# A change to a kernel

A Trainium2 kernel in Tile. Each change is traced through the code before it is run; then its result is given, and at the end why.

## The inputs

From the reference program:

~~~python
D_MODEL = 1024
BATCH = 1
SEQ = 512
DEPTH = 2
HEAD_DIM = 64
SC_WIDTH = 512
SC_TAPS = 3
DA_HEADS = 8
DA_WIDTH = DA_HEADS * HEAD_DIM
DA_PAIRS = ((128, 1), (512, 4), (2048, 16))
CC_WIDTH = 512
CC_TAPS = 31
SB_HEADS = 8
SB_WIDTH = SB_HEADS * HEAD_DIM
BLOCK_Q = 128
D_FF = 2816
FFN_TAPS = 3
REL_BUCKETS = 32
REL_MAX_DIST = 2048
EPS = 1e-6
N_EVEN = (DEPTH + 1) // 2
N_ODD = DEPTH // 2
EVEN_IN = 3 * SC_WIDTH + 3 * DA_WIDTH
EVEN_MIX = SC_WIDTH + DA_WIDTH
ODD_IN = 2 * CC_WIDTH + 3 * SB_WIDTH
ODD_MIX = CC_WIDTH + SB_WIDTH
kernel_name = "hybrid_shortconv_dilated_conformer_stickbreak"
_drawn_inputs = setup_inputs
def setup_inputs(seed: int = 0) -> dict:
    key = jax.random.key(seed)
    ks = jax.random.split(key, 20)
    nrm = lambda k, shape, scale: jax.random.normal(k, shape, jnp.float32) * scale
    return {
        "x": nrm(ks[0], (BATCH, SEQ, D_MODEL), 1.0),
        "norm_g": 1.0 + nrm(ks[1], (DEPTH, 4, D_MODEL), 0.05),
        "rel_bias": nrm(ks[2], (REL_BUCKETS, DA_HEADS), 0.5),
        "w_in_even": nrm(ks[3], (N_EVEN, D_MODEL, EVEN_IN), D_MODEL ** -0.5),
        "w_out_even": nrm(ks[4], (N_EVEN, EVEN_MIX, D_MODEL), EVEN_MIX ** -0.5),
        "w_sc": nrm(ks[5], (N_EVEN, SC_TAPS, SC_WIDTH), SC_TAPS ** -0.5),
        "w_in_odd": nrm(ks[6], (N_ODD, D_MODEL, ODD_IN), D_MODEL ** -0.5),
        "w_out_odd": nrm(ks[7], (N_ODD, ODD_MIX, D_MODEL), ODD_MIX ** -0.5),
        "w_cc": nrm(ks[8], (N_ODD, CC_TAPS, CC_WIDTH), CC_TAPS ** -0.5),
        "b_cc": nrm(ks[9], (N_ODD, CC_WIDTH), 0.02),
        "ln_cc_g": 1.0 + nrm(ks[10], (N_ODD, CC_WIDTH), 0.05),
        "ln_cc_b": nrm(ks[11], (N_ODD, CC_WIDTH), 0.02),
        "w_up": nrm(ks[12], (DEPTH, D_MODEL, 2 * D_FF), D_MODEL ** -0.5),
        "w_ffn_conv": nrm(ks[13], (DEPTH, FFN_TAPS, D_FF), FFN_TAPS ** -0.5),
        "b_ffn_conv": nrm(ks[14], (DEPTH, D_FF), 0.02),
        "w_down": nrm(ks[15], (DEPTH, D_FF, D_MODEL), D_FF ** -0.5),
    }
def setup_inputs(seed=0):
    import zlib
    import numpy as np
    out = dict(_drawn_inputs(seed))
    spreads = {}
    factors = {'b_cc': 3.66, 'ln_cc_b': 7.483, 'b_ffn_conv': 3.616}
    for name, (base, spread) in spreads.items():
        noise = np.random.default_rng([zlib.crc32(name.encode()), seed]).standard_normal(out[name].shape)
        drawn = base * np.exp(spread * noise) if base else spread * noise
        out[name] = __import__('jax').numpy.asarray(drawn.astype(out[name].dtype))
    for name, factor in factors.items():
        out[name] = (out[name] * factor).astype(out[name].dtype)
    return out
~~~

## The kernel

This version passes the check below.

~~~python
import math
from contextlib import ExitStack
import concourse.bass as bass
import concourse.tile as tile
from concourse import mybir
from concourse.masks import make_identity
from concourse._compat import with_exitstack
F32 = mybir.dt.float32
F32R = mybir.dt.float32r
BF16 = mybir.dt.bfloat16
AF = mybir.ActivationFunctionType
ALU = mybir.AluOpType
PSUM = bass.MemoryType.PSUM
DRAM = bass.MemoryType.DRAM
P = 128
S = 512
NT = S // P
D = 1024
KD = D // P
DFF = 2816
NF = DFF // P
ROUNDS = ((0, 8), (8, 7), (15, 7))
NH = 8
HD = 64
EPS = 1e-6
NEG = -1e30
TW = 640
NB_T4 = 25
NB_T2 = 7
NB_RBC = 2
NB_WR = 4
NB_WH = 6
NWARM = 10
NG = 2
NPART = 3
LN_AT = (("a", 7, 1), ("b", 7, 1), ("b", 7, 3), ("o", 15), ("o", 21))
C_AT = 1
Q_EVEN = (2, 1.5, 1.5, 1.5, 1.5, 1.5, 1.5, 1.4)
Q_ODD = (3.5, 3, 2, 1, 1, 1, 1, 1)
PRE_FILL = 6
POOL_CONV = (1, 3)
NB_CP = 2
O_PRE = ("g1", "a1", "q0", "k0")
O_LATE = ("g0", "a0")
O_FIRST = ("c1", "q0", "c0", "c3")
O_FILL = ("v", "q1", "c2", "q2", "q3")
PART_K = ((4, 5), (6,))
W_STEP = (0.0, 0.0)
POOL_W = (0.0, 0.5)
W_PRE = (1.0, 0.55)
W_UNIT = (2.0, 2.2)
MANUAL = {mybir.EngineType.PE}
VO_NG = 0
VO_SC = VO_NG + 64
VO_CC = VO_SC + 12
VO_BCC = VO_CC + 124
VO_LNG = VO_BCC + 4
VO_LNB = VO_LNG + 4
VO_FC = VO_LNB + 4
VO_FB = VO_FC + 132
VW = VO_FB + 44
def o_col(n):
    return {"a": 0, "g": 4, "q": 8, "k": 12}[n[0]] + int(n[1])
@with_exitstack
def trunk_kernel(ctx, tc, xT, vecs, relb, onehot, lnc, maskb,
                 w1e, wve, woe, w1o, wvo, woo, wup, wd0, wd1, wd2, outT):
    nc = tc.nc
    wdn = (wd0, wd1, wd2)
    cpool = ctx.enter_context(tc.tile_pool(name="cpool", bufs=1))
    wpool = ctx.enter_context(tc.tile_pool(name="wpool", bufs=1))
    big = ctx.enter_context(tc.tile_pool(name="big", bufs=1))
    tmp = ctx.enter_context(tc.tile_pool(name="tmp", bufs=1))
    sml = ctx.enter_context(tc.tile_pool(name="sml", bufs=4))
    psd = ctx.enter_context(tc.tile_pool(name="psd", bufs=1, space=PSUM))
    dram = ctx.enter_context(tc.tile_pool(name="dram", bufs=1, space=DRAM))
    cnt = [0]
    last_v = [None]
    last_a = [None]
    due_w = [0.0, 0.0]
    def nm(s):
        cnt[0] += 1
        return f"{s}{cnt[0]}"
    def T4(shape=(P, 2, S), dt=F32R, n="t4"):
        return big.tile(list(shape), dt, tag="t4", name=nm(n), bufs=NB_T4)
    def T2(n="t2", shape=(P, S), dt=F32):
        return tmp.tile(list(shape), dt, tag="t2", name=nm(n), bufs=NB_T2)
    def PB(n="ps"):
        return psd.tile([P, S], F32, tag="ps", name=nm(n), bufs=8)
    def SM(n, w=NT):
        return sml.tile([P, w], F32, tag=n, name=nm(n))
    def vc(i):
        return vec[:, i:i + 1]
    HV = ((0, 0, S // 2), (1, S // 2, S))
    warm = cpool.tile([P, S], BF16, name="warm")
    nc.gpsimd.memset(warm, 0.0)
    wps = PB("warm")
    for _ in range(NWARM):
        nc.tensor.matmul(wps, warm[:, 0:P], warm, start=True, stop=True)
    vec = cpool.tile([P, VW], F32, name="vec")
    nc.scalar.dma_start(vec, vecs)
    x_t = [cpool.tile([P, S], F32, name=f"x{k}") for k in range(KD)]
    def load_x(ks):
        for k in ks:
            nc.sync.dma_start(x_t[k], xT[k])
    ident = cpool.tile([P, P], F32, name="ident")
    make_identity(nc, ident)
    identb = cpool.tile([P, P], BF16, name="identb")
    nc.vector.tensor_copy(identb, ident)
    onesd = cpool.tile([P, 1], F32, name="onesd")
    nc.vector.memset(onesd, 1.0 / D)
    onesc = cpool.tile([P, 1], F32, name="onesc")
    nc.vector.memset(onesc, 1.0 / 512)
    mhalf = cpool.tile([P, NT], F32, name="mhalf")
    nc.vector.memset(mhalf, -0.5)
    rb_sb = cpool.tile([32, NH], F32, name="rb_sb")
    nc.gpsimd.dma_start(rb_sb, relb)
    oh_sb = T4((32, TW), F32, "oh")
    nc.gpsimd.dma_start(oh_sb, onehot)
    lc_sb = T4((1, TW), F32, "lc")
    nc.gpsimd.dma_start(lc_sb, lnc)
    one8 = cpool.tile([1, NH], F32, name="one8")
    nc.vector.memset(one8, 1.0)
    mk_sb = cpool.tile([P, P], BF16, name="mk_sb")
    mk_f = T2("mkf", (P, P))
    nc.gpsimd.dma_start(mk_f, maskb)
    nc.vector.tensor_copy(mk_sb, mk_f)
    def wsplit(raw, wh, wl, sl):
        last_a[0] = nc.scalar.copy(wh[:, sl], raw[:, sl]).ins
        due_w[0] += due_w[1]
        if due_w[0] >= 1:
            due_w[0] -= 1
            nc.gpsimd.tensor_tensor(wl[:, sl], raw[:, sl], wh[:, sl].bitcast(F32), op=ALU.subtract)
        else:
            last_v[0] = nc.vector.tensor_tensor(wl[:, sl], raw[:, sl], wh[:, sl].bitcast(F32),
                                                op=ALU.subtract).ins
    def walloc(n):
        raw = wpool.tile([P, n], F32, tag="wr", name=nm("wr"), bufs=NB_WR)
        wh = wpool.tile([P, n], F32R, tag="wh", name=nm("wh"), bufs=NB_WH)
        wl = wpool.tile([P, n], F32R, tag="wl", name=nm("wl"), bufs=NB_WH)
        return raw, wh, wl
    def wchunk(src, n):
        raw, wh, wl = walloc(n)
        nc.sync.dma_start(raw, src)
        wsplit(raw, wh, wl, slice(0, n))
        return wh, wl
    def kview(w):
        return w.rearrange("p (k c) -> p k c", c=P)
    def wtile(src, nk):
        wh, wl = wchunk(src, nk * P)
        return kview(wh), kview(wl)
    def mm3(ps, ah, al, bh, bl, first, last):
        nc.tensor.matmul(ps, ah, bh, start=first, stop=False)
        nc.tensor.matmul(ps, ah, bl, start=False, stop=False)
        nc.tensor.matmul(ps, al, bh, start=False, stop=last)
    def kstep(ps, w, k, r, first, last, c0=0, c1=S):
        mm3(ps[:, c0:c1], w[0][:, k], w[1][:, k], r[:, 0, c0:c1], r[:, 1, c0:c1], first, last)
    def mm_tile(ps, w, rhs, nk, c0=0, c1=S):
        for k in range(nk):
            kstep(ps, w, k, rhs[k], k == 0, k == nk - 1, c0, c1)
    def split(dst_h, dst_l, src):
        last_a[0] = nc.scalar.copy(dst_h, src).ins
        last_v[0] = nc.vector.tensor_tensor(dst_l, src, dst_h.bitcast(F32), op=ALU.subtract).ins
    def col_sum(accs, ones, t0=0, t1=NT):
        ps = PB("st")
        for t in range(t0, t1):
            for i, a in enumerate(accs):
                nc.tensor.matmul(ps[:, t:t + 1], a[:, t * P:(t + 1) * P], ones,
                                 start=(i == 0), stop=(i == len(accs) - 1))
        return ps
    def rsq(col, ps, t0=0, t1=NT):
        c0 = SM("c0")
        nc.vector.tensor_scalar(c0[:, t0:t1], ps[:, t0:t1], EPS, None, ALU.add)
        nc.gpsimd.tensor_tensor(col[:, t0:t1], c0[:, t0:t1], mhalf[:, t0:t1], ALU.pow)
    def bcast(col, t0=0, t1=NT):
        ps = PB("bc")
        for t in range(t0, t1):
            nc.tensor.matmul(ps[:, t * P:(t + 1) * P], col[:, t:t + 1].broadcast_to([P, P]), ident,
                             start=True, stop=True)
        return ps
    def ng(l, i, k):
        return vc(VO_NG + (l * 4 + i) * KD + k)
    def RBC():
        return tmp.tile([P, S], F32, tag="rbc", name=nm("rbc"), bufs=NB_RBC)
    class Norm:
        def __init__(self):
            self.us = [T4(n="u") for _ in range(KD)]
            self.col = SM("col")
            self.bc = RBC()
    def make_u(nr, l, i, k, c0, c1):
        g, u, x = ng(l, i, k), nr.us[k], x_t[k]
        nc.scalar.activation(u[:, 0, c0:c1], x[:, c0:c1], AF.Copy, scale=g)
        nc.vector.scalar_tensor_tensor(u[:, 1, c0:c1], x[:, c0:c1], g, u[:, 0, c0:c1].bitcast(F32),
                                       op0=ALU.mult, op1=ALU.subtract)
    def sqadd(acc, y, k, c0, c1):
        if k == 0:
            nc.scalar.activation(acc[:, c0:c1], y[:, c0:c1], AF.Square)
            return None
        sq = T2("sq")
        nc.scalar.activation(sq[:, c0:c1], y[:, c0:c1], AF.Square)
        nc.vector.tensor_tensor(acc[:, c0:c1], acc[:, c0:c1], sq[:, c0:c1], op=ALU.add)
    def first_stats(nr):
        acc = T2("acc")
        for k in range(KD):
            if k == 0:
                nc.gpsimd.tensor_tensor(acc, x_t[k], x_t[k], op=ALU.mult)
            else:
                sq = T2("sq")
                nc.gpsimd.tensor_tensor(sq, x_t[k], x_t[k], op=ALU.mult)
                nc.gpsimd.tensor_tensor(acc, acc, sq, op=ALU.add)
        r = Stage(nr.col, [acc], onesd, None, nr.bc)
        nr.late = (r.sums, r.cast)
    def first_group(srcs):
        nr = Norm()
        ws = [walloc(KD * P) for _ in srcs]
        hs = (slice(0, KD * P // 2), slice(KD * P // 2, KD * P))
        order = [("x", 0), ("w", 0), ("w", 1), ("x", 1), ("w", 2), ("w", 3), ("x", 2), ("x", 3)]
        for what, i in order:
            if what == "x":
                load_x([i])
                make_u(nr, 0, 0, i, 0, S)
            else:
                nc.sync.dma_start(ws[i][0][:, hs[0]], srcs[i][:, hs[0]])
                wsplit(*ws[i], hs[0])
        for i in range(4):
            nc.sync.dma_start(ws[i][0][:, hs[1]], srcs[i][:, hs[1]])
            load_x([4 + i])
            wsplit(*ws[i], hs[1])
            make_u(nr, 0, 0, 4 + i, 0, S)
        pss = [PB("sg") for _ in srcs]
        group(pss, [(kview(w[1]), kview(w[2])) for w in ws], nr, None)
        first_stats(nr)
        return nr, pss
    def half_x(l, i_post, ys, bc, hv, nr, nxt):
        _, c0, c1 = HV[hv]
        for k in range(KD):
            y, x = ys[k], x_t[k]
            nc.vector.scalar_tensor_tensor(y[:, c0:c1], y[:, c0:c1], ng(l, i_post, k), bc[:, c0:c1],
                                           op0=ALU.mult, op1=ALU.mult)
            nc.gpsimd.tensor_tensor(x[:, c0:c1], x[:, c0:c1], y[:, c0:c1], op=ALU.add)
            if nxt:
                make_u(nr, nxt[0], nxt[1], k, c0, c1)
            else:
                nc.sync.dma_start(outT[k][:, c0:c1], x[:, c0:c1])
    class Stage:
        def __init__(self, col, accs, ones, hv, bc=None):
            self.col, self.accs, self.ones, self.bc = col, accs, ones, bc
            self.t = (0, NT) if hv is None else (HV[hv][1] // P, HV[hv][2] // P)
        def sums(self):
            rsq(self.col, col_sum(self.accs, self.ones, *self.t), *self.t)
        def cast(self):
            pb = bcast(self.col, *self.t)
            if self.bc is not None:
                sl = slice(self.t[0] * P, self.t[1] * P)
                nc.scalar.copy(self.bc[:, sl], pb[:, sl])
            return pb
    def xsq(acc, hv):
        for k in range(KD):
            sqadd(acc, x_t[k], k, *HV[hv][1:])
    def transition(l, i_post, ys, post_half, nxt, srcs):
        ws = [wtile(s, KD) for s in srcs]
        col = SM("pcol")
        nr, acc = Norm(), T2("acc")
        pss = [PB("sg") for _ in srcs]
        box = {}
        a0 = post_half(0, None)
        s0 = Stage(col, a0, onesd, 0)
        a1 = post_half(1, s0.sums)
        s1 = Stage(col, a1, onesd, 1)
        bc0 = s0.cast()
        half_x(l, i_post, ys, bc0, 0, nr, nxt)
        r0, r1 = Stage(nr.col, [acc], onesd, 0, nr.bc), Stage(nr.col, [acc], onesd, 1, nr.bc)
        def second():
            half_x(l, i_post, ys, s1.cast(), 1, nr, nxt)
            xsq(acc, 0)
        group(pss, ws, nr, 0, {1: s1.sums, 4: second})
        group(pss, ws, nr, 1, {4: r0.sums, 7: r0.cast})
        xsq(acc, 1)
        nr.late = (r1.sums, r1.cast)
        return nr, pss
    def finish(l, i_post, ys, post_half):
        col = SM("pcol")
        s0 = Stage(col, post_half(0, None), onesd, 0)
        s1 = Stage(col, post_half(1, s0.sums), onesd, 1)
        half_x(l, i_post, ys, s0.cast(), 0, None, None)
        s1.sums()
        half_x(l, i_post, ys, s1.cast(), 1, None, None)
    def group(pss, ws, nr, hv, hooks={}):
        c0, c1 = (0, S) if hv is None else HV[hv][1:]
        for k in range(KD):
            if k in hooks:
                hooks[k]()
            for ps, w in zip(pss, ws):
                kstep(ps, w, k, nr.us[k], k == 0, k == KD - 1, c0, c1)
    def ytiles():
        ts = [T4((P, 2, S), F32, "y") for _ in range(KD // 2)]
        return [ts[k // 2][:, k % 2] for k in range(KD)]
    def last_proj(wsrc, rhs, nk, evac, ys):
        acc = T2("acc")
        for m in range(KD - NG):
            w = wtile(wsrc[m], nk)
            ps = PB("pp")
            mm_tile(ps, w, rhs, nk)
            evac(m, ps, 0, S)
            sqadd(acc, ys[m], m, 0, S)
        ws = [wtile(wsrc[m], nk) for m in range(KD - NG, KD)]
        pss = [PB("pp") for _ in range(NG)]
        def half(hv, hook):
            _, c0, c1 = HV[hv]
            for i in range(NG):
                mm_tile(pss[i], ws[i], rhs, nk, c0, c1)
                if i == 0 and hook:
                    hook()
                m = KD - NG + i
                evac(m, pss[i], c0, c1)
                if i < NG - 1:
                    sqadd(acc, ys[m], m, c0, c1)
                else:
                    sq = T2("sq")
                    nc.scalar.activation(sq[:, c0:c1], ys[m][:, c0:c1], AF.Square)
                    last = sq
            return [acc, last]
        return half
    def ffn_tile(l, j, pg, pu, bc):
        cw = [vc(VO_FC + (l * NF + j) * 3 + q) for q in range(3)]
        gs = T2("gs")
        nc.vector.tensor_tensor(gs, pg, bc, op=ALU.mult)
        c = T2("c")
        nc.scalar.activation(c, gs, AF.Identity, bias=vc(VO_FB + l * NF + j), scale=cw[2])
        nc.vector.scalar_tensor_tensor(c[:, 1:S], gs[:, 0:S - 1], cw[1], c[:, 1:S],
                                       op0=ALU.mult, op1=ALU.add)
        nc.vector.scalar_tensor_tensor(c[:, 2:S], gs[:, 0:S - 2], cw[0], c[:, 2:S],
                                       op0=ALU.mult, op1=ALU.add)
        nc.scalar.activation(c, c, AF.Silu)
        nc.gpsimd.tensor_tensor(c, c, bc, op=ALU.mult)
        f = T2("f")
        nc.vector.tensor_tensor(f, pu, c, op=ALU.mult)
        a = T4(n="act")
        split(a[:, 0], a[:, 1], f)
        return a
    def ffn(l, nr, pre, ys):
        def up(j, hooks=(None, None)):
            pg, pu = PB("pg"), PB("pu")
            mm_tile(pg, wtile(wup[l, j], KD), nr.us, KD)
            if hooks[0]:
                hooks[0]()
            mm_tile(pu, wtile(wup[l, NF + j], KD), nr.us, KD)
            if hooks[1]:
                hooks[1]()
            return pg, pu
        for r, (j0, nj) in enumerate(ROUNDS):
            acts = []
            for j in range(j0, j0 + nj):
                if j < 2:
                    if j == 0:
                        third = up(2, nr.late)
                    pg, pu = pre[2 * j], pre[2 * j + 1]
                elif j == 2:
                    pg, pu = third
                else:
                    pg, pu = up(j)
                acts.append(ffn_tile(l, j, pg, pu, nr.bc))
            if r < 2:
                for m in range(KD):
                    ps = PB("pp")
                    mm_tile(ps, wtile(wdn[r][l, m], nj), acts, nj)
                    if r == 0:
                        nc.scalar.copy(ys[m], ps)
                    else:
                        nc.vector.tensor_tensor(ys[m], ys[m], ps, op=ALU.add)
        def evac(m, ps, c0, c1):
            nc.vector.tensor_tensor(ys[m][:, c0:c1], ys[m][:, c0:c1], ps[:, c0:c1], op=ALU.add)
        return last_proj(wdn[2][l], acts, ROUNDS[2][1], evac, ys)
    def copy_evac(ys):
        def evac(m, ps, c0, c1):
            nc.scalar.copy(ys[m][:, c0:c1], ps[:, c0:c1])
        return evac
    def proj_steps(src, us, out):
        w = wtile(src, KD)
        ps = PB("pj")
        for k in range(KD):
            kstep(ps, w, k, us[k], k == 0, k == KD - 1)
            yield
        out(ps)
    def v_steps(src, us, col, vs):
        pss = [PB("pv") for _ in range(NT)]
        for q in range(4):
            wh, wl = wchunk(src[q], 1024)
            wh = wh.rearrange("p (k c) -> p k c", c=512)
            wl = wl.rearrange("p (k c) -> p k c", c=512)
            for kk in range(2):
                k = 2 * q + kk
                for t in range(NT):
                    sl = slice(t * P, (t + 1) * P)
                    mm3(pss[t], us[k][:, 0, sl], us[k][:, 1, sl], wh[:, kk], wl[:, kk],
                        k == 0, k == KD - 1)
                    yield
        for t in range(NT):
            v = T4((P, NH, 2, HD), F32R, "v")
            pv = pss[t].rearrange("p (h d) -> p h d", d=HD)
            nc.scalar.activation(v[:, :, 0], pv, AF.Copy, scale=col[:, t:t + 1])
            nc.vector.scalar_tensor_tensor(v[:, :, 1], pv, col[:, t:t + 1], v[:, :, 0].bitcast(F32),
                                           op0=ALU.mult, op1=ALU.subtract)
            vs.append(v.rearrange("p h a d -> p h (a d)"))
    def run_all(g):
        for _ in g:
            pass
    class Filler:
        def __init__(self, tick=None):
            self.q, self.cur, self.tick = [], None, tick
        def add(self, g):
            self.q.append(g)
        def take(self, n):
            while n > 0:
                if self.cur is None:
                    if not self.q:
                        return
                    self.cur = self.q.pop(0)
                try:
                    next(self.cur)
                    n -= 1
                    if self.tick:
                        self.tick()
                except StopIteration:
                    self.cur = None
        def drain(self):
            self.take(1 << 30)
    def qk_evac(ps, bc, scale, dst):
        o = T4(n="qk")
        if bc is None:
            split(o[:, 0], o[:, 1], ps)
        else:
            t = T2("qk")
            if scale is None:
                nc.vector.tensor_tensor(t, ps, bc, op=ALU.mult)
            else:
                nc.vector.scalar_tensor_tensor(t, ps, scale, bc, op0=ALU.mult, op1=ALU.mult)
            split(o[:, 0], o[:, 1], t)
        dst.append(o)
    def PT():
        a, b, c = T4(n="pt"), T4(n="pt"), T4((P, 2, 2, S // 2), n="pt")
        return (a, b), c
    def pt_split(pts, ps, i):
        isl = slice(i * P, (i + 1) * P)
        m = min(i + 1, 2)
        v = ps[:, 0:m * P].rearrange("p (j t) -> p j t", t=P)
        split(pts[0][0][:, 0:m, isl], pts[0][1][:, 0:m, isl], v)
        if i >= 2:
            m = i - 1
            v = ps[:, 2 * P:(i + 1) * P].rearrange("p (j t) -> p j t", t=P)
            csl = slice((i - 2) * P, (i - 1) * P)
            split(pts[1][:, 0, 0:m, csl], pts[1][:, 1, 0:m, csl], v)
    def pt_rhs(pts, j, a):
        if j < 2:
            return pts[0][a][:, j, j * P:S]
        return pts[1][:, a, j - 2, (j - 2) * P:S // 2]
    def attention(steps_a, vs, filler, quota, qks, mix, lag=2, hooks={}):
        pend = []
        state = {}
        def do_b():
            h, i, L = pend.pop(0)
            n = (i + 1) * P
            if i == 0:
                state[h] = PT()
            ps = PB("tp")
            for j in range(i + 1):
                nc.tensor.transpose(out=ps[:, j * P:(j + 1) * P], in_=L[:, j * P:(j + 1) * P], identity=ident)
            pt_split(state[h], ps, i)
        def do_c(h):
            pts = state.pop(h)
            pr, par = divmod(h, 2)
            po = PB("po")
            for j in range(NT):
                for a in range(2):
                    nc.tensor.matmul(po[:, j * P:S], vs[j][:, h], pt_rhs(pts, j, a),
                                     start=(j == 0 and a == 0), stop=(j == NT - 1 and a == 1))
            if par == 0:
                state["y", pr] = T2("yt")
            yt = state["y", pr]
            lo = T2("pvlo")
            nc.scalar.copy(lo[0:HD], po[HD:P])
            nc.vector.tensor_tensor(yt[par * HD:(par + 1) * HD], po[0:HD], lo[0:HD], op=ALU.add)
            if par == 1:
                y = T4(n="yb")
                split(y[:, 0], y[:, 1], yt)
                mix[4 + pr] = y
        seq = []
        units = [(h, i) for h in range(NH) for i in range(NT)]
        for n, (h, i) in enumerate(units):
            seq.append(("a", h, i))
            if n >= lag:
                ph, pi = units[n - lag]
                seq.append(("b", ph, pi))
                if pi == C_AT and ph > 0:
                    seq.append(("c", ph - 1, 0))
        for ph, pi in units[-lag:]:
            seq.append(("b", ph, pi))
        seq.append(("c", NH - 1, 0))
        for op, h, i in seq:
            if (op, h, i) in hooks:
                hooks[op, h, i]()
            if op == "a":
                if h % 2 == 0 and i == 0 and h > 0:
                    while len(qks[h // 2]) < 2:
                        filler.take(1)
                pend.append((h, i, steps_a(h, i, *qks[h // 2])))
            elif op == "b":
                do_b()
            else:
                if h == 0:
                    while len(vs) < NT:
                        filler.take(1)
                do_c(h)
            state["f"] = state.get("f", 0.0) + quota(h, op)
            n = int(state["f"])
            state["f"] -= n
            filler.take(n)
    def mixer_even(nr, pre):
        us, col, bc = nr.us, nr.col, nr.bc
        mix = [None] * KD
        vs = []
        qks = [[] for _ in range(NH // 2)]
        def qk(pr):
            yield from proj_steps(w1e[12 + pr], us, lambda ps: qk_evac(ps, bc, 0.125, qks[pr]))
            yield from proj_steps(w1e[16 + pr], us, lambda ps: qk_evac(ps, bc, None, qks[pr]))
        g = qk(1)
        for hook in nr.late:
            for _ in range(KD // 2):
                next(g)
            hook()
        run_all(g)
        fl = Filler()
        fl.add(v_steps(wve, us, col, vs))
        qk_evac(pre[0], bc, 0.125, qks[0])
        qk_evac(pre[1], bc, None, qks[0])
        zb = dram.tile([NH, P, TW], F32, name="zb")
        zr = dram.tile([NH, TW], F32, name="zr")
        fr = T4((NH, TW), F32, "fr")
        for c0, cn in ((0, 512), (512, TW - 512)):
            ps = PB("fb")
            nc.tensor.matmul(ps[0:NH, 0:cn], rb_sb, oh_sb[:, c0:c0 + cn], start=True, stop=False)
            nc.tensor.matmul(ps[0:NH, 0:cn], one8, lc_sb[:, c0:c0 + cn], start=False, stop=True)
            nc.scalar.copy(fr[:, c0:c0 + cn], ps[0:NH, 0:cn])
        nc.gpsimd.dma_start(zr, fr)
        zs = []
        def load_z(h):
            nc.gpsimd.dma_start(zb[h], zr[h:h + 1].broadcast_to([P, TW]))
            if h % 2 == 0:
                load_z.t = T4((P, 2, S), F32, "zt")
            src = zb[h].rearrange("p w -> (p w)")[P - 1:P - 1 + P * (TW - 1)]
            src = src.rearrange("(p w) -> p w", w=TW - 1)[:, 0:S]
            nc.gpsimd.dma_start(load_z.t[:, h % 2], src)
            zs.append(load_z.t[:, h % 2])
        for h in range(4):
            load_z(h)
        fl.drain()
        def sc(j, given=None):
            st = {}
            def put(name):
                def f(ps):
                    if name == "gb":
                        c = st["c"]
                        nc.gpsimd.tensor_tensor(c, c, bc, op=ALU.mult)
                        ff = T2("scf")
                        nc.vector.tensor_tensor(ff, ps, c, op=ALU.mult)
                        y = T4(n="ya")
                        split(y[:, 0], y[:, 1], ff)
                        mix[j] = y
                        return
                    t = T2(name)
                    nc.vector.tensor_tensor(t, ps, bc, op=ALU.mult)
                    st[name] = t
                    if name == "xa":
                        gc = st["gc"]
                        nc.gpsimd.tensor_tensor(t, t, gc, op=ALU.mult)
                        cw = [vc(VO_SC + j * 3 + q) for q in range(3)]
                        c = T2("scc")
                        nc.scalar.activation(c, t, AF.Copy, scale=cw[2])
                        nc.vector.scalar_tensor_tensor(c[:, 1:S], t[:, 0:S - 1], cw[1], c[:, 1:S],
                                                       op0=ALU.mult, op1=ALU.add)
                        nc.vector.scalar_tensor_tensor(c[:, 2:S], t[:, 0:S - 2], cw[0], c[:, 2:S],
                                                       op0=ALU.mult, op1=ALU.add)
                        st["c"] = c
                return f
            if given:
                put("gc")(given[0])
                put("xa")(given[1])
            else:
                yield from proj_steps(w1e[4 + j], us, put("gc"))
                yield from proj_steps(w1e[8 + j], us, put("xa"))
            yield from proj_steps(w1e[j], us, put("gb"))
        fl.add(sc(0, pre[2:4]))
        for g in (qk(2), sc(1), qk(3), sc(2), sc(3)):
            fl.add(g)
        def step_a(h, i, q, k):
            if i == 0:
                if h >= 2 and h + 2 < NH:
                    load_z(h + 2)
                step_a.mx, step_a.nmx, step_a.den, step_a.rden = SM("mx"), SM("nmx"), SM("den"), SM("rden")
            mx, nmx, den, rden = step_a.mx, step_a.nmx, step_a.den, step_a.rden
            rs = slice((h % 2) * HD, (h % 2 + 1) * HD)
            n = (i + 1) * P
            isl = slice(i * P, n)
            ps = PB("s")
            mm3(ps[:, 0:n], q[rs, 0, isl], q[rs, 1, isl], k[rs, 0, 0:n], k[rs, 1, 0:n], True, True)
            L = T2("L")
            nc.vector.tensor_tensor_reduce(
                out=L[:, 0:n], in0=ps[:, 0:n], in1=zs[h][:, S - n:S], scale=1.0, scalar=-3e38,
                op0=ALU.add, op1=ALU.max, accum_out=mx[:, i:i + 1])
            nc.vector.tensor_scalar(nmx[:, i:i + 1], mx[:, i:i + 1], -1.0, None, ALU.mult)
            nc.scalar.activation(L[:, 0:n], L[:, 0:n], AF.Exp, bias=nmx[:, i:i + 1],
                                 accum_out=den[:, i:i + 1])
            nc.vector.reciprocal(rden[:, i:i + 1], den[:, i:i + 1])
            nc.vector.tensor_scalar(L[:, 0:n], L[:, 0:n], rden[:, i:i + 1], None, ALU.mult)
            return L
        attention(step_a, vs, fl, lambda h, op: Q_EVEN[h], qks, mix)
        fl.drain()
        return mix
    def mixer_odd(nr, pre):
        us, col, bc = nr.us, nr.col, nr.bc
        mix = [None] * KD
        vs = []
        qks = [[] for _ in range(NH // 2)]
        banks = dict(zip(O_PRE, pre))
        def src(n):
            return w1o[o_col(n)]
        def proj(n):
            if n in banks:
                return
            w = wtile(src(n), KD)
            ps = PB("pj")
            for k in range(KD):
                kstep(ps, w, k, us[k], k == 0, k == KD - 1)
                yield
            banks[n] = ps
        for n, hook in zip(O_LATE, nr.late):
            run_all(proj(n))
            hook()
        ones = tmp.tile([P, S], F32, tag="rbc", name="ones", bufs=NB_RBC)
        nc.gpsimd.memset(ones, 1.0)
        scol, ncol = SM("scol"), SM("ncol")
        nc.vector.tensor_scalar(scol, col, 0.125, None, ALU.mult)
        nc.vector.tensor_scalar(ncol, col, -0.125, None, ALU.mult)
        gps = [T4((P, 2, S), F32, "gp") for _ in range(2)]
        ats = [T4((P, 2, S), F32, "ca") for _ in range(2)]
        gp = [gps[j // 2][:, j % 2] for j in range(4)]
        accs = [ats[j // 2][:, j % 2] for j in range(4)]
        def glu(j, pg, pa):
            sg = T2("sg")
            nc.vector.tensor_tensor(sg, pg, bc, op=ALU.mult)
            nc.scalar.activation(sg, sg, AF.Sigmoid)
            g, acc = gp[j], accs[j]
            nc.vector.tensor_tensor(g, pa, bc, op=ALU.mult)
            nc.gpsimd.tensor_tensor(g, g, sg, op=ALU.mult)
            def cw(q):
                return vc(VO_CC + j * 31 + q)
            if j in POOL_CONV:
                aops.extend(conv_act(acc, g, cw, j))
            else:
                ops.extend(conv(acc, g, cw, j))
        def conv(out, g, cw, j):
            box = []
            def tap0():
                box.append(PB("cv"))
                nc.vector.tensor_scalar(box[0], g, cw(30), vc(VO_BCC + j), ALU.mult, ALU.add)
            def tap(d):
                return lambda: nc.vector.scalar_tensor_tensor(
                    box[0][:, d:S], g[:, 0:S - d], cw(30 - d), box[0][:, d:S],
                    op0=ALU.mult, op1=ALU.add)
            return [tap0] + [tap(d) for d in range(1, 31)] + [lambda: nc.vector.tensor_copy(out, box[0])]
        def conv_act(acc, g, cw, j):
            def tap0():
                nc.scalar.activation(acc, g, AF.Identity, bias=vc(VO_BCC + j), scale=cw(30))
            def tap(d):
                def f():
                    pr = tmp.tile([P, S], F32, tag="cp", name=nm("cp"), bufs=NB_CP)
                    nc.scalar.activation(pr[:, 0:S - d], g[:, 0:S - d], AF.Copy, scale=cw(30 - d))
                    nc.gpsimd.tensor_tensor(acc[:, d:S], acc[:, d:S], pr[:, 0:S - d], op=ALU.add)
                return f
            return [tap0] + [tap(d) for d in range(1, 31)]
        ops, aops = [], []
        due = [0.0, 0.0]
        def weave(n):
            for i, (q, after) in enumerate(((ops, last_v), (aops, last_a))):
                due[i] += n[i]
                while due[i] >= 1 and q:
                    due[i] -= 1
                    with tc.issue_after(after[0]):
                        q.pop(0)()
        def ga(j):
            yield from proj(f"g{j}")
            yield from proj(f"a{j}")
            glu(j, banks[f"g{j}"], banks[f"a{j}"])
        def qk(pr):
            for n, b in ((f"q{pr}", None), (f"k{pr}", bc)):
                yield from proj(n)
                qk_evac(banks[n], b, None, qks[pr])
        def item(n):
            if n == "v":
                return v_steps(wvo, us, col, vs)
            return (ga if n[0] == "c" else qk)(int(n[1]))
        due_w[1] = POOL_W[0]
        for n in O_FIRST:
            for _ in item(n):
                weave(W_PRE)
        due_w[1] = POOL_W[1]
        fl = Filler(lambda: weave(W_STEP))
        for n in O_FILL:
            fl.add(item(n))
        def step_a(h, i, q, k):
            rs = slice((h % 2) * HD, (h % 2 + 1) * HD)
            n = (i + 1) * P
            isl = slice(i * P, n)
            ps = PB("z")
            mm3(ps[:, 0:n], q[rs, 0, isl], q[rs, 1, isl], k[rs, 0, 0:n], k[rs, 1, 0:n], True, False)
            nc.tensor.matmul(ps[:, isl], identb, mk_sb, start=False, stop=True)
            b, g = T2("b"), ps
            nc.scalar.activation(b[:, 0:n], ps[:, 0:n], AF.Sigmoid, scale=scol[:, i:i + 1])
            last_a[0] = nc.scalar.activation(g[:, 0:n], ps[:, 0:n], AF.Sigmoid, scale=ncol[:, i:i + 1]).ins
            r = g[:, 0:n][:, ::-1]
            nc.vector.tensor_tensor_scan(r, r, ones[:, 0:n], 1.0, ALU.mult, ALU.mult)
            last_v[0] = nc.vector.tensor_tensor(b[:, 0:n - 1], b[:, 0:n - 1], g[:, 1:n], op=ALU.mult).ins
            weave(W_UNIT)
            return b
        def quota(h, op):
            return Q_ODD[h]
        pss, wts = [], []
        def parts():
            wts.extend(wtile(woo[m], KD) for m in range(NPART))
            pss.extend(PB("pp") for m in range(NPART))
            for ks in PART_K:
                for m in range(NPART):
                    for k in ks:
                        while mix[k] is None:
                            yield
                        kstep(pss[m], wts[m], k, mix[k], k == 4, False)
                        yield
        fl.add(parts())
        def total(ts, n):
            t = T2(n)
            nc.vector.tensor_tensor(t, ts[0], ts[1], op=ALU.add)
            nc.vector.tensor_tensor(t, t, ts[2], op=ALU.add)
            nc.vector.tensor_tensor(t, t, ts[3], op=ALU.add)
            return t
        st = {}
        def ln0():
            weave((1000, 1000))
            st["a"] = total(accs, "asum")
        def ln1():
            ms = col_sum([st["a"]], onesc)
            st["m"] = SM("mcol")
            nc.vector.tensor_copy(st["m"], ms[:, 0:NT])
        def ln2():
            mbc = bcast(st["m"])
            sqs = []
            for j in range(4):
                nc.vector.tensor_tensor(accs[j], accs[j], mbc, op=ALU.subtract)
                sq = T2("lsq")
                nc.scalar.activation(sq, accs[j], AF.Square)
                sqs.append(sq)
            st["q"] = total(sqs, "qsum")
        def ln3():
            st["r"] = SM("rcol")
            rsq(st["r"], col_sum([st["q"]], onesc))
        def ln4():
            rbc = bcast(st["r"])
            for j in range(4):
                nc.vector.tensor_tensor(accs[j], accs[j], rbc, op=ALU.mult)
                f = T2("lnf")
                nc.scalar.activation(f, accs[j], AF.Silu, bias=vc(VO_LNB + j), scale=vc(VO_LNG + j))
                y = T4(n="yc")
                split(y[:, 0], y[:, 1], f)
                mix[j] = y
        fl.take(PRE_FILL)
        hooks = dict(zip(LN_AT, (ln0, ln1, ln2, ln3, ln4)))
        attention(step_a, vs, fl, quota, qks, mix, hooks=hooks)
        fl.drain()
        due_w[1] = 0.0
        return mix, pss, wts, hooks
    def out_odd(mix, pss, wts, hooks, ys):
        acc = T2("acc")
        seen = {m: {k for ks in PART_K for k in ks} for m in range(NPART)}
        count = [0]
        def step(m, k):
            if ("o", count[0]) in hooks:
                hooks["o", count[0]]()
            count[0] += 1
            if m == len(pss):
                wts.append(wtile(woo[m], KD))
                pss.append(PB("pp"))
            done = seen.setdefault(m, set())
            if k not in done:
                done.add(k)
                kstep(pss[m], wts[m], k, mix[k], len(done) == 1, len(done) == KD)
        n = KD - NG
        for m in range(n):
            for k in (4, 5, 6):
                step(m, k)
        for m in range(n):
            step(m, 7)
        for m in range(n):
            for k in range(4):
                step(m, k)
            nc.scalar.copy(ys[m], pss[m])
            sqadd(acc, ys[m], m, 0, S)
        ws = [wtile(woo[m], KD) for m in range(KD - NG, KD)]
        pl = [PB("pp") for _ in range(NG)]
        def half(hv, hook):
            _, c0, c1 = HV[hv]
            for i in range(NG):
                m = KD - NG + i
                mm_tile(pl[i], ws[i], mix, KD, c0, c1)
                if i == 0 and hook:
                    hook()
                nc.scalar.copy(ys[m][:, c0:c1], pl[i][:, c0:c1])
                if i < NG - 1:
                    sqadd(acc, ys[m], m, c0, c1)
                else:
                    last = T2("sq")
                    nc.scalar.activation(last[:, c0:c1], ys[m][:, c0:c1], AF.Square)
            return [acc, last]
        return half
    def ffn_srcs(l):
        return [wup[l, 0], wup[l, NF], wup[l, 1], wup[l, NF + 1]]
    ctx.enter_context(tc.manual_schedule(engines=MANUAL))
    with tc.manual_schedule(engines={mybir.EngineType.Activation, mybir.EngineType.DVE}):
        nr, pre = first_group([w1e[m] for m in (12, 16, 4, 8)])
    for l in range(2):
        if l == 0:
            mix = mixer_even(nr, pre)
            ys = ytiles()
            half = last_proj(woe, mix, KD, copy_evac(ys), ys)
        else:
            res = mixer_odd(nr, pre)
            ys = ytiles()
            half = out_odd(*res, ys)
        nr, pre = transition(l, 1, ys, half, (l, 2), ffn_srcs(l))
        ys = ytiles()
        half = ffn(l, nr, pre, ys)
        if l == 0:
            nr, pre = transition(l, 3, ys, half, (1, 0), [w1o[o_col(n)] for n in O_PRE])
        else:
            finish(l, 3, ys, half)
def _consts():
    import numpy as np
    w = np.arange(TW)
    d = 511 - w
    dd = np.maximum(d, 1).astype(np.float32)
    big = 16 + (np.log(dd / np.float32(16)) / np.float32(math.log(2048 / 16)) * np.float32(16)).astype(np.int32)
    b = np.where(d < 16, d, np.minimum(big, 31))
    onehot = np.zeros((32, TW), np.float32)
    lnc = np.full((1, TW), NEG, np.float32)
    for i in range(TW):
        if d[i] >= 0:
            onehot[b[i], i] = 1.0
            c = int(d[i] <= 128) + int(d[i] % 4 == 0) + int(d[i] % 16 == 0)
            if c:
                lnc[0, i] = math.log(c)
    r = np.arange(P)
    mask = np.where(r[:, None] <= r[None, :], NEG, 0.0).astype(np.float32)
    return onehot, lnc, mask
def _layout(inputs):
    import numpy as np
    def f(n):
        return np.asarray(inputs[n])
    def mblk(w, k=P):
        kk, m = w.shape[0] // P, w.shape[1] // P
        return w.reshape(kk, P, m, P).transpose(2, 1, 0, 3).reshape(m, P, kk * P)
    def vblk(w):
        return w.reshape(4, 2, P, 512).transpose(0, 2, 1, 3).reshape(4, P, 1024)
    def chan(v):
        return v.reshape(v.shape[0], -1, P).transpose(2, 1, 0)
    a = {}
    a["xT"] = f("x")[0].T.reshape(KD, P, S)
    parts = [f("norm_g").reshape(8 * KD, P).T]
    parts.append(chan(f("w_sc")[0]).reshape(P, -1))
    parts.append(chan(f("w_cc")[0]).reshape(P, -1))
    for n in ("b_cc", "ln_cc_g", "ln_cc_b"):
        parts.append(f(n).reshape(4, P).T)
    parts.append(np.concatenate([chan(f("w_ffn_conv")[l]).reshape(P, -1) for l in range(2)], 1))
    parts.append(f("b_ffn_conv").reshape(2 * NF, P).T)
    a["vecs"] = np.concatenate(parts, 1)
    a["relb"] = f("rel_bias")
    a["onehot"], a["lnc"], a["maskb"] = _consts()
    we = f("w_in_even")[0]
    a["w1e"] = mblk(we[:, :2560])
    a["wve"] = vblk(we[:, 2560:])
    a["woe"] = mblk(f("w_out_even")[0])
    wo = f("w_in_odd")[0]
    a["w1o"] = mblk(wo[:, :2048])
    a["wvo"] = vblk(wo[:, 2048:])
    a["woo"] = mblk(f("w_out_odd")[0])
    wu = f("w_up")
    a["wup"] = np.stack([mblk(wu[l]) for l in range(2)])
    wd = f("w_down")
    for r, (j0, nj) in enumerate(ROUNDS):
        a[f"wd{r}"] = np.stack([mblk(wd[l][j0 * P:(j0 + nj) * P]) for l in range(2)])
    return {n: np.ascontiguousarray(v) for n, v in a.items()}
_ORDER = ["xT", "vecs", "relb", "onehot", "lnc", "maskb", "w1e", "wve", "woe", "w1o", "wvo",
          "woo", "wup", "wd0", "wd1", "wd2"]
def kernel(**inputs):
    import numpy as _np
    import concourse.bacc as _bacc
    import concourse.tile as _tile
    from concourse import mybir as _mybir
    from concourse.bass_utils import run_bass_kernel_spmd as _run
    lay = _layout(inputs)
    nc = _bacc.Bacc("TRN2", target_bir_lowering=False, num_devices=1)
    arrays, args = {}, []
    for name in _ORDER:
        arr = lay[name]
        arrays[f"in_{name}_dram"] = arr
        args.append(nc.dram_tensor(f"in_{name}_dram", arr.shape, _mybir.dt.from_np(arr.dtype),
                                   kind="ExternalInput").ap())
    args.append(nc.dram_tensor("outT_dram", (KD, P, S), F32, kind="ExternalOutput").ap())
    with _tile.TileContext(nc) as tc:
        trunk_kernel(tc, *args)
    r = _run(nc, [arrays], core_ids=[0])
    got = r.results[0]["outT_dram"].reshape(D, S).T
    return _np.ascontiguousarray(got)[None]
~~~

## The check

Each version is built for the chip and then run in the instruction-level simulator with its race detector on. The run must end, and the outputs must be finite and agree with the reference within bounds. A version can fail by a data race, a semaphore race, a deadlock, NaN or inf, wrong values, a read of memory that it has not written, or a refusal by the build. The simulator fills memory that was never written with NaN and refuses most reads of bytes that still belong to an earlier tile. Tile gives a tile its slot at its first write; tiles of one tag take their slots in the order in which the code first writes them, while other ready work may be reordered; a deadlock over slots is found when the kernel is built.

## Change 1, to the kernel above

~~~diff
--- before.py
+++ after.py
@@ -46,6 +46,8 @@
 O_FILL = ("v", "q1", "c2", "q2", "q3")
 PART_K = ((4, 5), (6,))
 W_STEP = (0.0, 0.0)
+LOOK = 2
+O_MANUAL = {mybir.EngineType.Activation, mybir.EngineType.DVE, mybir.EngineType.Pool}
 POOL_W = (0.0, 0.5)
 W_PRE = (1.0, 0.55)
 W_UNIT = (2.0, 2.2)
@@ -381,12 +383,10 @@
             kstep(ps, w, k, us[k], k == 0, k == KD - 1)
             yield
         out(ps)
-    def v_steps(src, us, col, vs):
+    def v_steps(get, us, col, vs):
         pss = [PB("pv") for _ in range(NT)]
         for q in range(4):
-            wh, wl = wchunk(src[q], 1024)
-            wh = wh.rearrange("p (k c) -> p k c", c=512)
-            wl = wl.rearrange("p (k c) -> p k c", c=512)
+            wh, wl = (w.rearrange("p (a b) c -> p a (b c)", b=4) for w in get(q))
             for kk in range(2):
                 k = 2 * q + kk
                 for t in range(NT):
@@ -529,7 +529,7 @@
             hook()
         run_all(g)
         fl = Filler()
-        fl.add(v_steps(wve, us, col, vs))
+        fl.add(v_steps(lambda q: wtile(wve[q], KD), us, col, vs))
         qk_evac(pre[0], bc, 0.125, qks[0])
         qk_evac(pre[1], bc, None, qks[0])
         zb = dram.tile([NH, P, TW], F32, name="zb")
@@ -626,12 +626,24 @@
         def proj(n):
             if n in banks:
                 return
-            w = wtile(src(n), KD)
+            w = wget(n)
             ps = PB("pj")
             for k in range(KD):
                 kstep(ps, w, k, us[k], k == 0, k == KD - 1)
                 yield
             banks[n] = ps
+        names = list(O_LATE)
+        for n in O_FIRST + O_FILL:
+            names += {"v": ["v0", "v1", "v2", "v3"], "c": ["g" + n[1:], "a" + n[1:]],
+                      "q": [n, "k" + n[1:]]}[n[0]]
+        names = [n for i, n in enumerate(names) if n not in O_PRE and n not in names[:i]]
+        names += [f"o{m}" for m in range(KD - NG)]
+        wready = {}
+        def wget(n):
+            while names and (n not in wready or len(wready) <= LOOK):
+                m = names.pop(0)
+                wready[m] = wtile({"v": wvo, "o": woo}[m[0]][int(m[1])] if m[0] in "vo" else src(m), KD)
+            return wready.pop(n)
         for n, hook in zip(O_LATE, nr.late):
             run_all(proj(n))
             hook()
@@ -684,8 +696,11 @@
                 due[i] += n[i]
                 while due[i] >= 1 and q:
                     due[i] -= 1
-                    with tc.issue_after(after[0]):
+                    if O_MANUAL:
                         q.pop(0)()
+                    else:
+                        with tc.issue_after(after[0]):
+                            q.pop(0)()
         def ga(j):
             yield from proj(f"g{j}")
             yield from proj(f"a{j}")
@@ -696,7 +711,7 @@
                 qk_evac(banks[n], b, None, qks[pr])
         def item(n):
             if n == "v":
-                return v_steps(wvo, us, col, vs)
+                return v_steps(lambda q: wget(f"v{q}"), us, col, vs)
             return (ga if n[0] == "c" else qk)(int(n[1]))
         due_w[1] = POOL_W[0]
         for n in O_FIRST:
@@ -725,7 +740,7 @@
             return Q_ODD[h]
         pss, wts = [], []
         def parts():
-            wts.extend(wtile(woo[m], KD) for m in range(NPART))
+            wts.extend(wget(f"o{m}") for m in range(NPART))
             pss.extend(PB("pp") for m in range(NPART))
             for ks in PART_K:
                 for m in range(NPART):
@@ -775,8 +790,8 @@
         attention(step_a, vs, fl, quota, qks, mix, hooks=hooks)
         fl.drain()
         due_w[1] = 0.0
-        return mix, pss, wts, hooks
-    def out_odd(mix, pss, wts, hooks, ys):
+        return mix, pss, wts, hooks, wget
+    def out_odd(mix, pss, wts, hooks, wget, ys):
         acc = T2("acc")
         seen = {m: {k for ks in PART_K for k in ks} for m in range(NPART)}
         count = [0]
@@ -785,13 +800,14 @@
                 hooks["o", count[0]]()
             count[0] += 1
             if m == len(pss):
-                wts.append(wtile(woo[m], KD))
+                wts.append(wget(f"o{m}"))
                 pss.append(PB("pp"))
             done = seen.setdefault(m, set())
             if k not in done:
                 done.add(k)
                 kstep(pss[m], wts[m], k, mix[k], len(done) == 1, len(done) == KD)
         n = KD - NG
+        ws = []
         for m in range(n):
             for k in (4, 5, 6):
                 step(m, k)
@@ -800,9 +816,10 @@
         for m in range(n):
             for k in range(4):
                 step(m, k)
+            if m < NG:
+                ws.append(wtile(woo[n + m], KD))
             nc.scalar.copy(ys[m], pss[m])
             sqadd(acc, ys[m], m, 0, S)
-        ws = [wtile(woo[m], KD) for m in range(KD - NG, KD)]
         pl = [PB("pp") for _ in range(NG)]
         def half(hv, hook):
             _, c0, c1 = HV[hv]
@@ -830,9 +847,10 @@
             ys = ytiles()
             half = last_proj(woe, mix, KD, copy_evac(ys), ys)
         else:
-            res = mixer_odd(nr, pre)
-            ys = ytiles()
-            half = out_odd(*res, ys)
+            with tc.manual_schedule(engines=O_MANUAL or MANUAL):
+                res = mixer_odd(nr, pre)
+                ys = ytiles()
+                half = out_odd(*res, ys)
         nr, pre = transition(l, 1, ys, half, (l, 2), ffn_srcs(l))
         ys = ytiles()
         half = ffn(l, nr, pre, ys)
~~~

### Trace

1. The diff by hunk.
   - Constants LOOK=2 and O_MANUAL={Activation, DVE, Pool}.
   - `v_steps` takes a getter and regroups the [128,8,128] view to [128,2,512].
   - The even mixer passes `wtile(wve[q], KD)`.
   - `names`/`wready`/`wget` load odd weights ahead (tags wr 4, wh 6, wl 6).
   - `weave` drops `issue_after`.
   - The odd v, `parts` and `out_odd` use `wget`.
   - `ws` for woo[6], woo[7] moves into the m loop.
   - The odd mixer and `out_odd` run inside a nested `manual_schedule`.

2. Is the regrouped view the same data? `wtile(src, 8)` loads 8*128 = 1024 columns, as `wchunk(src[q], 1024)` did. Element (a,b,c) sits at (4a+b)*128+c, so `wh[:, kk]` covers kk*512 to kk*512+511, step 1. The generator unpacks into two views. Same bytes, same [128,512] moving operand; closed.

3. Does each `wget(n)` return its own weight? `names` starts g0, a0. From O_FIRST, c1 gives g1, a1 (in O_PRE, dropped); q0 and k0 are dropped; c0 gives repeats, dropped; c3 gives g3, a3. O_FILL gives v0..v3, q1, k1, g2, a2, q2, k2, q3, k3. Then o0..o5. Calls follow the same order, since Filler finishes one generator before the next. `m[0] in "vo"` picks wvo or woo and the digit indexes it; others use `src(m)`. At k3 the queue still leads to o0, and o5 is last; after that `names` is empty and o4, o5 are found in `wready`. No KeyError.

4. How many wh/wl slots are live in program order? First call: g0, a0, g3 load (3), g0 popped. Middle call, v1: v1 and v2 are ready and v3 loads, while v0's matmuls are already issued: 3 live. At `parts`: o0, o1 ready; wget(o0) loads o2, wget(o1) loads o3, wget(o2) loads o4: 5 live. `out_odd` m=3 loads o5: 6 live, exactly NB_WH. The slot it takes is k3's, whose ksteps are complete in program order.
   `ws.append(wtile(woo[n + m], KD))` at m=0 needs a seventh tile. It comes after k=0..3 of m=0, and 4..7 came before, so o0 has no later reader. At m=1 the same holds for o1. The transition's four tiles then take o2..o5, all finished. No backward wait forms. Each wr tile is read only by its own `wsplit`.

5. With ACT, DVE and Pool in code order, a tile whose slot is freed only by a later instruction on the engine that writes the tile would deadlock. So the check is whether program-order liveness of each tag fits. T4 has 25 slots. Filler steps: 6 before attention, then 3.5, 3, 2, 1 per operation by head. v ends after 32 steps, q1/k1 at 40/48, c2 at 64, q2/k2 at 72/80, q3/k3 at 88/96.
   Running sums: a13 49, c0 55.5, c1 76.5, b22 79.5, b23 82.5, b30 84.5. So k2 is evacuated in b23's take, before b30 writes two PT tiles. Live at b30: us 8, v 4, q1/k1 2 (a33 still reads them), q2/k2 2, PT2 3, PT3 2, yb 1, ca 2, and gp. With gp at 2 this gives 26, one above 25.

6. Is the first gp tile already free? It holds g0 and g1. The c3 projections give 16 weaves: 16 `ops`, 8.8 of `aops`. Each step_a adds 2.0 and 2.2. conv(0) has 32 ops, done after 8 step_a calls; conv_act(1) has 31, done by call 11 (8.8+24.2=33), that is a22. b30 comes after call 15. So gp counts 1 and the total is exactly 25. It fits.
   Earlier, at b10: us 8, gp 2, ca 1 (the second starts at `aops` 32), v 4, q0/k0 2, q1 1, PT0 3, PT1 2 = 23. k1 follows a13, which frees q0/k0. Later at b40: us 8, gp 1, ca 2, v 4, qk2 2, q3 1, PT3 3, PT4 2, yb 1 = 24. k3 comes after the last us reader, which frees 8. The third PT tile is first written at i=2, after do_c of the previous head.

7. T2 has 7 slots. Normal attention: three b tiles, yt, and one transient. The tight place is `ln2`, before do_b of (7,3): pend holds one b; yt of pair 3 is live from c6 to c7; four lsq; then qsum: 1+1+4+1 = 7. asum was last read in ln1. It fits exactly. At ln0: two b and asum. At ln4: qsum is already read in ln3, leaving lnf transients.

8. PSUM has 8 banks. Start: four pre, g0, a0, and the stats bank: 7. Prefill: g3, a3, cv. During v: four pv, cv, z or tp. conv(0) and conv(2) are consecutive in `ops`, so one cv bank. `parts`: 3 plus z, tp, po, cv. `out_odd`: the o15 hook sees five pp plus st; the o21 hook six pp plus bc = 7. rbc: bc and ones, 2 of 2. cp: each product is read immediately, 2 slots suffice.

9. Does dropping `issue_after` remove a data wait? It only adds a NoSync order edge. Dependencies on g, acc and box[0] remain tracked by tile accesses. ln0 still drains both queues with 1000 each before `total(accs)`, and c2 was queued at step 64, well before a71. The returned `wget` unpacks through `out_odd(*res, ys)` in position.

10. The nested `manual_schedule` has the shape already used around `first_group`, which names ACT and DVE inside the PE one. How the inner set combines with the outer is not printed. All data flow runs forward in code either way. Pool gets the same elementwise and memset work, all on SBUF tiles, so no PSUM operand reaches it; the Trainium skill (PSUM page) forbids Pool only there.

11. Weighing: no fault was found. The riskiest place is T4 at b30 under strict order, 25 of 25, closed by `aops` and `ops` having finished channels 0 and 1 by a22; next is T2 at ln2, 7 of 7. The new weight slots close at 6 of 6. The forecast is a pass, with leftover risk in slot deadlock.

Verdict before the run: it passes the check (chance of passing: 83 in 100).

### Result

The version passed the check.

## Why change 1 passed

A near version deadlocked:

~~~text
DeadlockException: Deadlock detected!
Tile wh1190_6815 (needed by I-6818, InstTensorCopy from kernel.py::130) is waiting for a slot of tag 'wh' of pool 'wpool' (bufs=6); all of that tag's slots are held by wh1037_6146, wh1063_6262, wh1091_6396, wh1094_6402, wh1097_6408, wh1186_6799.
Tile wr1222_7011 (needed by I-7014, InstDMACopy from kernel.py::145) is waiting for a slot of tag 'wr' of pool 'wpool' (bufs=4); all of that tag's slots are held by wr1189_6814, wr1196_6839, wr1216_6999, wr1219_7005.
If the tiles on a line above must be live at the same time, raise bufs= for their tag or give some of them another tag.
  line 931, in kernel: with _tile.TileContext(nc) as tc:
~~~

From that version to this one:

~~~diff
--- before.py
+++ after.py
@@ -638,5 +638,5 @@
                       "q": [n, "k" + n[1:]]}[n[0]]
         names = [n for i, n in enumerate(names) if n not in O_PRE and n not in names[:i]]
-        names += [f"o{m}" for m in range(KD)]
+        names += [f"o{m}" for m in range(KD - NG)]
         wready = {}
         def wget(n):
@@ -808,4 +808,5 @@
                 kstep(pss[m], wts[m], k, mix[k], len(done) == 1, len(done) == KD)
         n = KD - NG
+        ws = []
         for m in range(n):
             for k in (4, 5, 6):
@@ -816,7 +817,8 @@
             for k in range(4):
                 step(m, k)
+            if m < NG:
+                ws.append(wtile(woo[n + m], KD))
             nc.scalar.copy(ys[m], pss[m])
             sqadd(acc, ys[m], m, 0, S)
-        ws = [wget(f"o{m}") for m in range(KD - NG, KD)]
         pl = [PB("pp") for _ in range(NG)]
         def half(hv, hook):
@@ -846,5 +848,5 @@
             half = last_proj(woe, mix, KD, copy_evac(ys), ys)
         else:
-            with tc.manual_schedule(engines=O_MANUAL):
+            with tc.manual_schedule(engines=O_MANUAL or MANUAL):
                 res = mixer_odd(nr, pre)
                 ys = ytiles()
~~~

The tightest place for weights is `out_odd`. `parts` leaves o0..o4 live and `wget("o3")` loads o5, so six `wh` tiles fill six slots. The slot of o0 is freed only by `step(0, k)` for k=0..3. Those need `mix[0..3]`, which `ln4` writes on ACT at count 21.

`names += [f"o{m}" for m in range(KD - NG)]` ends the look-ahead at o5. `ws.append(wtile(woo[n + m], KD))` asks for woo[6] and woo[7] only after the matmuls of m=0 and m=1, later in code than `ln4`.

The near version had `range(KD)`, so `wget("o4")`, at count 12, also loaded o6. Its `nc.scalar.copy` in `wsplit` then stood ahead of `ln4`'s ACT work in fixed order, while its slot waited for o0, which waited for `ln4`. The message shows wh1190_6815, needed by an InstTensorCopy, waiting for a slot, with six `wh` tiles holding all slots. By spacing of the names they are likely o0, o1, then o2..o4 together, and o5. wr1189_6814 is likely o6's raw tile. The `wr` line follows from it: the copies that free those tiles are stuck too. The rule comes from the message and the slot rule: a slot must not depend on work placed later on the same ordered engine.

The trace in hindsight. Step 4 decided it: six live at o5, and the seventh tile requested after o0's last read. Recounted: 25 of 25 T4 tiles at b30 with `gp` at one, since `aops` reaches 31 on the eleventh `step_a`; 7 of 7 T2 tiles at `ln2`; five `pp` banks at count 15. Step 4 gives the program order but leaves unsaid that `ln4` on ACT is the link that would close a cycle. Step 10 left open how nested `manual_schedule` sets combine, which is not printed. The result settles that doubt for this build, along with the tight slot counts; it settles nothing about a chip.

To carry over. When a change adds weight look-ahead and fixes engine order, count live tiles per tag at each request. Check that the slot it needs is freed without any work placed later on the engine that writes the new tile.
